# A change to a kernel

A Trainium2 kernel in raw Bass. Each change is traced through the code before it is run; then its result is given, and at the end why.

## The inputs

From the reference program:

~~~python
D_MODEL = 2048
BATCH = 1
SEQ = 256
DEPTH = 2
N_MIXERS = 3
EPS = 1e-6
SB_HEADS = 16
SB_HEAD_DIM = D_MODEL // SB_HEADS
SB_BLOCK = 128
GM_WIDTH = D_MODEL
GM_GROUPS = 16
GM_GROUP_DIM = GM_WIDTH // GM_GROUPS
GM_CHUNK = 128
RET_HEADS = 8
RET_QK_DIM = D_MODEL // RET_HEADS
RET_V_DIM = 2 * D_MODEL // RET_HEADS
RET_CHUNK = 128
ROPE_BASE = 10000.0
D_FF = -(-8 * D_MODEL // (3 * 256)) * 256
kernel_name = "hybrid_sb_gmlp_retention_trunk"
_drawn_inputs = setup_inputs
def setup_inputs(seed: int = 0) -> dict:
    key = jax.random.key(seed)
    ks = jax.random.split(key, 20)
    D, f32 = D_MODEL, jnp.float32
    n_sb = len(range(0, DEPTH, N_MIXERS))
    n_gm = len(range(1, DEPTH, N_MIXERS))
    n_ret = len(range(2, DEPTH, N_MIXERS))
    def w(k, shape, fan_in):
        return jax.random.normal(k, shape, f32) * (fan_in ** -0.5)
    def gain(k, shape):
        return 1.0 + 0.02 * jax.random.normal(k, shape, f32)
    return {
        "x": jax.random.normal(ks[0], (BATCH, SEQ, D), f32),
        "sb_norm": gain(ks[1], (n_sb, D)),
        "sb_w_qkv": w(ks[2], (n_sb, D, 3 * D), D),
        "sb_w_o": w(ks[3], (n_sb, D, D), D),
        "gm_norm": gain(ks[4], (n_gm, D)),
        "gm_w_in": w(ks[5], (n_gm, D, 2 * GM_WIDTH), D),
        "gm_v_norm": gain(ks[6], (n_gm, GM_WIDTH)),
        "gm_w_s": w(ks[7], (n_gm, GM_GROUPS, GM_CHUNK, GM_CHUNK), GM_CHUNK),
        "gm_b_s": 1.0 + 0.1 * jax.random.normal(ks[8], (n_gm, GM_GROUPS, GM_CHUNK), f32),
        "gm_w_o": w(ks[9], (n_gm, GM_WIDTH, D), GM_WIDTH),
        "ret_norm": gain(ks[10], (n_ret, D)),
        "ret_w_qkvg": w(ks[11], (n_ret, D, 6 * D), D),
        "ret_gn": gain(ks[12], (n_ret, 2 * D)),
        "ret_w_o": w(ks[13], (n_ret, 2 * D, D), 2 * D),
        "ffn_norm": gain(ks[14], (DEPTH, D)),
        "ffn_w_gate_up": w(ks[15], (DEPTH, D, 2 * D_FF), D),
        "ffn_w_down": w(ks[16], (DEPTH, D_FF, D), D_FF),
        "final_norm": gain(ks[17], (D,)),
    }
def setup_inputs(seed=0):
    import zlib
    import numpy as np
    out = dict(_drawn_inputs(seed))
    spreads = {}
    factors = {'sb_norm': 3.363,
     'gm_norm': 4.231,
     'gm_v_norm': 24.365,
     'ffn_norm': 3.083,
     'final_norm': 7.972,
     'gm_b_s': 2.741}
    for name, (base, spread) in spreads.items():
        noise = np.random.default_rng([zlib.crc32(name.encode()), seed]).standard_normal(out[name].shape)
        drawn = base * np.exp(spread * noise) if base else spread * noise
        out[name] = __import__('jax').numpy.asarray(drawn.astype(out[name].dtype))
    for name, factor in factors.items():
        out[name] = (out[name] * factor).astype(out[name].dtype)
    return out
~~~

## The kernel

This version passes the check below. Parts that the changes do not touch are left out, as marked.

~~~python
import concourse.bass as bass
from concourse import mybir
from contextlib import ExitStack
def hybrid_trunk(nc, x, sb_norm, sb_w_qkv, sb_w_o, gm_norm, gm_w_in, gm_v_norm, gm_w_s, gm_b_s, gm_w_o,
                 ffn_norm, ffn_w_gate_up, ffn_w_down, final_norm, out):
    f32 = mybir.dt.float32
    f32r = mybir.dt.float32r
    bf16 = mybir.dt.bfloat16
    ALU = mybir.AluOpType
    ACT = mybir.ActivationFunctionType
    AX = mybir.AxisListType
    P = 128
    Q = 32
    S, D = x.shape
    RT = S // P
    F = ffn_w_down.shape[1]
    CH = 512
    KD = D // P
    KF = F // P
    ND = D // CH
    NF = F // CH
    TC = CH // P
    A = (D - CH) // 2
    HEADS, DH = 16, D // 16
    HG = TC
    EPS = 1e-6
    SB_SCALE = float(DH) ** -0.5
    RING = 4
    LEAD = 3
    KP = 2
    PD = KD // KP
    PF = KF // KP
    assert PD % RING == 0 and 2 * PF % RING == 0
    AT_QKV = 0
    AT_SBO = AT_QKV + 3 * ND * PD
    AT_UP = [AT_SBO + ND * PD, 0]
    AT_DOWN = [AT_UP[0] + 2 * NF * PD, 0]
    AT_GMI = AT_DOWN[0] + ND * PF
    AT_GMO = AT_GMI + 2 * ND * PD
    AT_UP[1] = AT_GMO + ND * PD
    AT_DOWN[1] = AT_UP[1] + 2 * NF * PD
    PIECES = AT_DOWN[1] + ND * PF
    LATE = PD - TC // KP
    QK_FIRST = {15: (0, (0, 1)), 16: (0, (2, 3)), 17: (0, (4, 5)), 18: (0, (6, 7)), 19: (1, (0, 1)), 20: (1, (2,)),
                21: (1, (3, 4)), 22: (1, (5, 6)), 23: (1, (7,))}
    QK_ROUND = {PD * (1 + second) + 1 + n: (second, units) for second in range(2)
                for n, units in enumerate(((0, 1), (2,), (3,), (4,), (5,), (6,), (7,)))}
    PAIR = [(c, p) for ps in (range(LATE), range(LATE, PD)) for c in range(2) for p in ps]
    FIRST = PAIR + [(2, p) for p in range(PD)]
    SBO_PAIR = [(c, p) for c in range(2) for p in range(LATE)] + [(c, p) for p in range(LATE, PD) for c in range(2)]
    def half(v):
        return v % 2
    ctx = ExitStack()
    with ctx:
        def sb(name, shape, dt=f32):
            return ctx.enter_context(nc.sbuf_tensor(name, shape, dt))
        def sem(name):
            return ctx.enter_context(nc.semaphore(name))
        h = sb("h", [P, RT, D])
        xT = sb("xT", [P, KD, 2, S], f32r)
        xT_hi, xT_lo = xT[:, :, 0], xT[:, :, 1]
        raw = sb("raw", [P, RING, KP, CH])
        w_hi = sb("w_hi", [P, RING, KP, CH], f32r)
        w_lo = sb("w_lo", [P, RING, KP, CH], f32r)
# ... lines 65 to 85 left out
        HB = KF * S * 4
        def at(name, offset, shape, dt=f32):
            return nc.alloc_sbuf_tensor_at(name, shape, dt, offset=R0 + offset)
# ... lines 89 to 91 left out
        FREE = KD * S * 4
        CB = RT * CH * 4
# ... lines 94 to 98 left out
        ZW = 3 * P
        ZB = ZW * 4
# ... lines 101 to 113 left out
        acc = ctx.enter_context(nc.psum_tensor("acc", [P, 2 * RT * CH], f32))
        tp = [ctx.enter_context(nc.psum_tensor(f"tp{i}", [P, TC * S], f32)) for i in range(2)]
        raw_loaded = [sem(f"raw_loaded{i}") for i in range(RING)]
        hi_ready, lo_ready, used = sem("hi_ready"), sem("lo_ready"), sem("used")
# ... lines 118 to 121 left out
        x0_next_loaded, x0_rest_loaded, w0_half_loaded = sem("x0_next_loaded"), sem("x0_rest_loaded"), sem("w0_half_loaded")
        half_hi, half_lo, warm_filled = sem("half_hi"), sem("half_lo"), sem("warm_filled")
        n_turned = [sem(f"n{m}_turned") for m in range(4)]
        n_hi = [sem(f"n{m}_hi") for m in range(4)]
        n_lo = [sem(f"n{m}_lo") for m in range(4)]
# ... lines 127 to 151 left out
        out_r0, out_act, out_dve, stored = sem("out_r0"), sem("out_act"), sem("out_dve"), sem("stored")
        block = ctx.enter_context(nc.Block())
        def fills(base, it, per, p):
            return base // RING + it * (per // RING) + p // RING + 1
        def acc_at(chunk, rt):
            return acc[:, bass.ds(half(chunk) * (RT * CH) + rt * CH, CH)]
        def acc_both(chunk):
            return acc[:, bass.ds(half(chunk) * (RT * CH), RT * CH)].rearrange("p (r n) -> p r n", r=RT)
        def x_turned(k):
            return acc[:, RT * CH:RT * CH + S] if k == 1 else tp[half(k // TC)][:, k % TC * S:(k % TC + 1) * S]
        def tile(t, k):
            return t[:, bass.ds(k, 1), :].rearrange("p k t -> p (k t)")
        @block.sync
        def _(sp):
            def load_x(cs, done):
                sp.dma_start(h[:, :, cs], x[:, cs].rearrange("(r p) n -> p r n", p=P)).then_inc(done, 16)
            def load(base, it, per, p, src, k0):
                if not (base == 0 and isinstance(it, int) and it == 0 and p < RING):
                    sp.wait_ge(lo_ready, base + it * per + p - RING + 1)
                sp.dma_start(raw[:, p % RING], src[:, k0:k0 + KP, :]).then_inc(raw_loaded[p % RING], 16)
            qkv = sb_w_qkv[0].rearrange("(k p) n -> p k n", p=P)
            def first_round():
# ... lines 174 to 185 left out
            def qkv_body(j):
                for sec in range(3):
                    src = qkv[:, :, bass.ds(j * CH + sec * D, CH)]
                    for p in range(PD):
                        load(AT_QKV, j, 3 * PD, sec * PD + p, src, p * KP)
            def square(base, w, first=0):
                src = w.rearrange("(k p) n -> p k n", p=P)
                with sp.Fori(first, w.shape[1] // CH) as c:
                    for p in range(PD):
                        load(base, c, PD, p, src[:, :, bass.ds(c * CH, CH)], p * KP)
# ... lines 196 to 234 left out
        def _(pool):
            for t, v in ((ident[:, :], 0.0), (below[:, :], 1.0), (upto[:, :], 1.0), (stop[:, :], 1.0),
                         (minus_half[:, :], -0.5), (left[:, ZW:ZW + 2], 1.0), (probT[:, :], 0.0)):
                nc.gpsimd.memset(t, v).then_inc(consts_filled, 1)
            pool.wait_ge(consts_filled, 7)
            def select(t, op, fill, base, pattern, mul):
                return nc.gpsimd.affine_select(out=t, in_=t, compare_op=op, fill=fill, base=base, pattern=pattern,
                                               channel_multiplier=mul)
            select(ident[:, :], ALU.not_equal, 1.0, 0, [[-1, P]], 1).then_inc(consts_ready, 1)
            select(below[:, :], ALU.is_gt, 0.0, 0, [[-1, P]], 1).then_inc(consts_ready, 1)
            select(upto[:, :], ALU.is_ge, 0.0, 0, [[1, P]], -1).then_inc(consts_ready, 1)
            select(stop[:, 0:P], ALU.is_ge, 0.0, 0, [[1, P]], -1).then_inc(consts_ready, 1)
            select(stop[:, P:3 * P], ALU.is_ge, 0.0, -P, [[1, 2 * P]], -1).then_inc(consts_ready, 1)
            for m, src in enumerate((ffn_norm[0], gm_norm[0], ffn_norm[1])):
                nc.gpsimd.dma_start(rows[m * KD:(m + 1) * KD, :],
                                    src.rearrange("(k p) -> k p", p=P)).then_inc(rows_loaded, 16)
            nc.gpsimd.dma_start(rows[3 * KD:4 * KD, :], gm_b_s[0]).then_inc(rows_loaded, 16)
            def power(m):
                pool.wait_ge(n_total[m], 1)
                nc.gpsimd.tensor_tensor(out=rstd[:, m, :], in0=total[:, m, :], in1=minus_half[:, :],
                                        op=ALU.pow).then_inc(n_rstd[m], 1)
            power(0)
            nc.gpsimd.dma_start(gain_bc[:, :], gm_v_norm[0:1, :].to_broadcast([P, D])).then_inc(vgain_loaded, 16)
            power(1)
            pool.wait_ge(used, AT_GMI)
            nc.gpsimd.dma_start(ws_raw[:, :, :], gm_w_s[0].rearrange("g t s -> t g s")).then_inc(ws_loaded, 16)
            power(2)
            power(5)
            pool.wait_ge(vn_ready, RT)
            nc.gpsimd.dma_start(gain_bc[:, :], final_norm[0:1, :].to_broadcast([P, D])).then_inc(fgain_loaded, 16)
            power(3)
            for r in range(RT):
                pool.wait_ge(total_r[r], 1)
                nc.gpsimd.tensor_tensor(out=rstd[:, 4, r:r + 1], in0=total[:, 4, r:r + 1],
                                        in1=minus_half[:, r:r + 1], op=ALU.pow).then_inc(rstd_r[r], 1)
        @block.scalar
        def _(act):
            act.dma_start(rows_first[:, :], sb_norm[0].rearrange("(k p) -> k p", p=P)).then_inc(first_loaded, 16)
            act.dma_start(h[:, :, P:2 * P], x[:, P:2 * P].rearrange("(r p) n -> p r n", p=P)).then_inc(x0_next_loaded, 16)
            def split(base, it, per, p):
                act.wait_ge(raw_loaded[p % RING], 16 * fills(base, it, per, p))
                if not (base == 0 and isinstance(it, int) and it == 0 and p < RING):
                    act.wait_ge(used, base + it * per + p - RING + 1)
                nc.scalar.activation(w_hi[:, p % RING], raw[:, p % RING], ACT.Copy).then_inc(hi_ready, 1)
            def ahead(base, it, per, p):
                if not (base == AT_DOWN[1] and isinstance(it, int) and base + it * per + p + LEAD >= PIECES):
                    split(base, it, per, p + LEAD)
            def turned_gained(m, c, seen):
                act.wait_ge(n_turned[m], seen)
                for k in range(TC):
                    last = nc.scalar.activation(tile(xT_hi, c * TC + k),
                                                tp[0 if m or half(c) == 0 else 1][:, k * S:(k + 1) * S], ACT.Copy,
                                                scale=cols[:, bass.ds(c * TC + (m * KD + k), 1)])
                last.then_inc(n_hi[m], 1)
            def x_tiles_gained(ks, seen):
                act.wait_ge(n_turned[0], seen)
                for k in ks:
                    nc.scalar.activation(tile(xT_hi, k), x_turned(k), ACT.Copy,
                                         scale=cols[:, k:k + 1]).then_inc(n_hi[0], 1)
            def split_half(p, n, done):
                ks = slice(n * KP // 2, (n + 1) * KP // 2)
                nc.scalar.activation(w_hi[:, p, ks], raw[:, p, ks], ACT.Copy).then_inc(done, 1)
            def squares(m, c, src):
                for r in range(RT):
                    last = nc.scalar.activation(junk[:, r], src[:, r], ACT.Square,
                                                accum_out=sumsq[:, m, r, bass.ds(c, 1)])
                last.then_inc(n_sq[m], 1)
            def carry(which, m, c):
                act.wait_ge(res_ready[which], c + 1)
                nc.scalar.activation(h[:, :, bass.ds(c * CH, CH)], res[:, :, :], ACT.Copy)
                squares(m, c, res)
            def norm_chunk(which, m, c):
                carry(which, m, c)
                turned_gained(m, c, c + 1)
            def q_or_k(j, sec, dst, done, t_end):
                act.wait_ge(used, AT_QKV + j * (3 * PD) + t_end)
                if not isinstance(j, int):
                    act.wait_ge(qk_turned, j * 2 - 1 + sec)
                for r in range(RT):
                    last = nc.scalar.activation(dst[:, r], acc_at(j * 3 + sec, r), ACT.Copy, scale=rstd[:, 0, r:r + 1])
                last.then_inc(done, 1)
            def qkT_copy(g, second):
                act.wait_ge(qk_turned, g * 2 + (1 + second))
                nc.scalar.activation((kT if second else qT)[:, :, :], (k_t if second else q_t)[:, :, :],
                                     ACT.Copy).then_inc(qkT_ready, 1)
            def v_scaled(j):
                act.wait_ge(used, AT_QKV + j * (3 * PD) + 3 * PD)
                for r in range(RT):
                    last = nc.scalar.activation(v_f[:, r], acc_at(j * 3 + 2, r), ACT.Copy, scale=rstd[:, 0, r:r + 1])
                last.then_inc(v_out, 1)
            def sigmoids(g, i):
                act.wait_ge(z_ready, g * HG + (i + 1))
                nc.scalar.activation(keep[:, :], tp[0][:, 0:ZW], ACT.Sigmoid, scale=-SB_SCALE)
                nc.scalar.activation(take[:, :], tp[0][:, 0:ZW], ACT.Sigmoid, scale=SB_SCALE).then_inc(sig_ready, 1)
            def probT_copy(g, i):
                act.wait_ge(pT_turned, i + 1)
                nc.scalar.activation(probT[:, :], tp[0][:, CH:CH + ZW], ACT.Copy).then_inc(pT_ready, 1)
            def probT_blocks(g, i, sources):
                if 0 in sources:
# ... lines 334 to 344 left out
            def o_high(g, i):
                act.wait_ge(o_ready, g * HG + (i + 1))
                nc.scalar.activation(tile(hid_hi, g * HG + i), tp[1][:, (i % 2) * CH:(i % 2) * CH + S],
                                     ACT.Copy).then_inc(o_hi, 1)
# ... lines 349 to 361 left out
            act.wait_ge(w0_half_loaded, 16)
            split_half(0, 0, half_hi)
            act.wait_ge(rows_turned, 1)
            nc.scalar.activation(cols[:, 0:KD], tp[1][:, 0:KD], ACT.Copy).then_inc(cols_ready, 1)
            act.wait_ge(cols_ready, 1)
            x_tiles_gained((0,), 1)
            x_tiles_gained((1,), 2)
            act.wait_ge(raw_loaded[0], 16)
            split_half(0, 1, hi_ready)
            x_tiles_gained((2, 3), 3)
            act.wait_ge(raw_loaded[1], 16)
            split_half(1, 0, half_hi)
            split_half(1, 1, hi_ready)
            x_tiles_gained((4, 5), 4)
            split(AT_QKV, 0, 3 * PD, 2)
            x_tiles_gained((6, 7), 4)
            def qkv_round(j, with_attention):
                for t in range(3 * PD):
                    if not with_attention and t == 1:
                        x_tiles_gained(range(2 * TC, 3 * TC), 5)
                    ahead(AT_QKV, j, 3 * PD, t)
                    if not with_attention:
                        if t == 8:
                            x_tiles_gained(range(3 * TC, 4 * TC), 6)
                        if 3 <= t < 3 + ND:
                            c = t - 3
# ... lines 388 to 410 left out
            for s in range(2 * PD):
# ... lines 412 to 423 left out
                if s == 2 * PD - 1:
                    norm_chunk(0, 1, 0)
            def residual_rest(which, m, base, first):
                with act.Fori(first, ND) as c:
                    for p in range(PD):
                        ahead(base, c, PD, p)
                        if p == 1:
                            carry(which, m, c - 1)
                        if p == 6:
                            turned_gained(m, c - 1, c)
            residual_rest(0, 1, AT_SBO, 2)
            def gate_silu(layer, i, pieces=PD):
                act.wait_ge(used, AT_UP[layer] + pieces + i * (2 * PD))
                for r in range(RT):
                    last = nc.scalar.activation(gate[:, r], acc_at(0, r), ACT.Silu,
                                                scale=rstd[:, 1 + 2 * layer, r:r + 1])
                last.then_inc(gate_ready[layer], 1)
            def hidden_high(layer, i):
                act.wait_ge(f_turned[layer], i + 1)
                nc.scalar.activation(hid_hi[:, bass.ds(i * TC, TC), :],
                                     tp[1][:, :].rearrange("p (k t) -> p k t", k=TC), ACT.Copy).then_inc(f_hi[layer], 1)
            def ffn_up(layer):
                m = 1 + 2 * layer
# ... lines 447 to 464 left out
            for it in range(ND // 2):
                for t in range(2 * PF):
# ... lines 467 to 472 left out
                    if t % PF == 6 and c >= 0:
                        turned_gained(2, c, c + 1)
            def gelu(c, dst, pieces=PD):
                act.wait_ge(used, AT_GMI + pieces + c * PD)
                for r in range(RT):
                    last = nc.scalar.activation(dst[r], acc_at(c, r), ACT.Gelu_apprx_tanh, scale=rstd[:, 2, r:r + 1])
                last.then_inc(gelu_ready, 1)
# ... lines 480 to 495 left out
            def y_high(c):
                act.wait_ge(y_turned, c + 1)
                nc.scalar.activation(hid_hi[:, bass.ds(c * TC, TC), :],
                                     tp[0][:, :].rearrange("p (k t) -> p k t", k=TC), ACT.Copy).then_inc(y_hi, 1)
            def u_chunk(c, carried):
                for p in range(PD):
                    ahead(AT_GMI + ND * PD, c, PD, p)
                    if p == 6 and carried:
                        y_high(c - 1)
                    if p == PD - 1:
                        gelu(c + ND, [u_s[:, r] for r in range(RT)])
# ... lines 507 to 515 left out
            def mean_squares(r, c):
                return nc.scalar.activation(junk[:, r], h[:, r, c * CH:(c + 1) * CH], ACT.Square, scale=float(D) ** -0.5,
                                            accum_out=sumsq[:, 4, r, c:c + 1])
            def final_squares(c):
                act.wait_ge(res_ready[3], c + 1)
                for r in range(RT):
                    last = mean_squares(r, c)
                last.then_inc(n_sq[4], 1)
# ... lines 524 to 540 left out
        def _(dve):
            def split(base, it, per, p):
                dve.wait_ge(hi_ready, base + it * per + p + 1)
                nc.vector.tensor_tensor(w_lo[:, p % RING], raw[:, p % RING], w_hi[:, p % RING].bitcast(f32),
                                        ALU.subtract).then_inc(lo_ready, 1)
            def ahead(base, it, per, p):
                if not (base == AT_DOWN[1] and isinstance(it, int) and base + it * per + p + LEAD >= PIECES):
                    split(base, it, per, p + LEAD)
            def gained_low(m, c, seen):
                dve.wait_ge(n_hi[m], seen)
                for k in range(TC):
                    last = nc.vector.scalar_tensor_tensor(
                        out=tile(xT_lo, c * TC + k), in0=tp[0 if m or half(c) == 0 else 1][:, k * S:(k + 1) * S],
                        scalar=cols[:, bass.ds(c * TC + (m * KD + k), 1)], in1=tile(xT_hi, c * TC + k).bitcast(f32),
                        op0=ALU.mult, op1=ALU.subtract)
                last.then_inc(n_lo[m], 1)
            def x_tiles_low(ks):
                for k in ks:
                    dve.wait_ge(n_hi[0], k // 2 * 2 + 2 if k >= KP else k + 1)
                    nc.vector.scalar_tensor_tensor(
                        out=tile(xT_lo, k), in0=x_turned(k),
                        scalar=cols[:, k:k + 1], in1=tile(xT_hi, k).bitcast(f32), op0=ALU.mult,
                        op1=ALU.subtract).then_inc(n_lo[0], 1)
            def split_half(p, n, ready, seen, done):
                ks = slice(n * KP // 2, (n + 1) * KP // 2)
                dve.wait_ge(ready, seen)
                nc.vector.tensor_tensor(w_lo[:, p, ks], raw[:, p, ks], w_hi[:, p, ks].bitcast(f32),
                                        ALU.subtract).then_inc(done, 1)
            def turn_res(p, ready, seen, done):
                units = ((0, 1), (2,), (3,), (4,), (5,), (6, 7))[p] if p < 6 else ()
                if p == 0:
                    dve.wait_ge(ready, seen)
                for n in units:
                    for b in (2 * (n % 2), 2 * (n % 2) + 1):
                        a = n // 2
                        last = nc.vector.transpose(
                            tp[0][b * Q:(b + 1) * Q, :].rearrange("p (k r q t) -> p k r q t", k=TC, r=RT, q=4)[:, :, :, a],
                            res[a * Q:(a + 1) * Q, :, :].rearrange("p r (k q c) -> p k r q c", k=TC, q=4)[:, :, :, b])
                if p == 5:
                    last.then_inc(done, 1)
            def mean_square(m, seen):
                dve.wait_ge(n_sq[m], seen)
                nc.vector.tensor_reduce(out=total[:, m, :], in_=sumsq[:, m], op=ALU.add, axis=AX.X).then_inc(n_step[m], 1)
                dve.wait_ge(n_step[m], 1)
                nc.vector.tensor_scalar(total[:, m, :], total[:, m, :], 1.0 / D, EPS, ALU.mult,
                                        ALU.add).then_inc(n_total[m], 1)
            def add_residual(which, chunk, seen, dst):
                dve.wait_ge(used, seen)
                nc.vector.tensor_tensor(dst, acc_both(chunk), h[:, :, bass.ds(chunk * CH, CH)],
                                        ALU.add).then_inc(res_ready[which], 1)
            def turn_x(c, units):
                if 0 in units:
                    dve.wait_ge(x_loaded[c], 16)
                    dve.wait_ge(n_lo[0], TC * (c - 1))
                for n in units:
                    for b in (2 * (n % 2), 2 * (n % 2) + 1):
                        a = n // 2
                        last = nc.vector.transpose(
                            tp[c % 2][b * Q:(b + 1) * Q, :].rearrange("p (k r q t) -> p k r q t", k=TC, r=RT,
                                                                       q=4)[:, :, :, a],
                            h[a * Q:(a + 1) * Q, :, c * CH:(c + 1) * CH].rearrange("p r (k q c) -> p k r q c", k=TC,
                                                                                   q=4)[:, :, :, b])
                if 7 in units:
                    last.then_inc(n_turned[0], 1)
            def turn_qk(j, second, units):
                src, dst, ready = (k_s, k_t, k_out) if second else (q_s, q_t, q_out)
                if 0 in units:
                    dve.wait_ge(ready, j + 1)
                for n in units:
                    for b in (2 * (n % 2), 2 * (n % 2) + 1):
                        a = n // 2
                        last = nc.vector.transpose(
                            dst[b * Q:(b + 1) * Q, :, :].rearrange("p k (r q t) -> p k r q t", r=RT, q=4)[:, :, :, a],
                            src[a * Q:(a + 1) * Q, :, :].rearrange("p r (k q c) -> p k r q c", k=TC, q=4)[:, :, :, b])
                if 7 in units:
                    last.then_inc(qk_turned, 1)
            def break_stick(g, i):
                n = g * HG + (i + 1)
                dve.wait_ge(sig_ready, n)
                nc.vector.tensor_tensor_scan(left[:, ZW - 1::-1], keep[:, ZW - 1::-1], stop[:, ZW - 1::-1], 1.0,
                                             ALU.mult, ALU.max).then_inc(scan_ready, 1)
                dve.wait_ge(scan_ready, n)
                nc.vector.tensor_tensor(prob[:, :], take[:, :], left[:, 1:ZW + 1], ALU.mult).then_inc(prod_ready, 1)
                dve.wait_ge(prod_ready, n)
                for b in (0, 2):
                    last = nc.vector.tensor_tensor(prob[:, b * P:(b + 1) * P], prob[:, b * P:(b + 1) * P], below[:, :],
                                                   ALU.mult)
                last.then_inc(prob_ready, 1)
            def turn_blocks(g, i):
                dve.wait_ge(prob_ready, g * HG + (i + 1))
                if i:
                    dve.wait_ge(pT_ready, g * HG + i)
                nc.vector.transpose(prob_blk[:, :], prob[:, :]).then_inc(blocks_turned, 1)
            def o_low(g, i):
                dve.wait_ge(o_hi, g * HG + (i + 1))
                nc.vector.tensor_tensor(tile(hid_lo, g * HG + i), tp[1][:, (i % 2) * CH:(i % 2) * CH + S],
                                        tile(hid_hi, g * HG + i).bitcast(f32), ALU.subtract).then_inc(o_lo, 1)
            def attention(g, t):
                for i in range(HG):
                    if t == 5 + 4 * i:
                        break_stick(g, i)
                        turn_blocks(g, i)
                for i in range(HG):
                    if t == 9 + 4 * i:
                        o_low(g, i)
            nc.vector.memset(junk[:, :, :], 0.0).then_inc(warm_filled, 1)
            split_half(0, 0, half_hi, 1, half_lo)
            dve.wait_ge(cols_ready, 1)
            x_tiles_low((0, 1))
            split_half(0, 1, hi_ready, 1, lo_ready)
            x_tiles_low((2, 3))
            split_half(1, 0, half_hi, 2, half_lo)
            split_half(1, 1, hi_ready, 2, lo_ready)
            x_tiles_low((4, 5))
            split(AT_QKV, 0, 3 * PD, 2)
            x_tiles_low((6, 7))
            dve.wait_ge(consts_ready, 5)
            def qkv_round(j, with_attention):
                for t in range(3 * PD):
                    if t == 1 and not with_attention:
                        x_tiles_low(range(2 * TC, 3 * TC))
                    ahead(AT_QKV, j, 3 * PD, t)
                    if not with_attention:
# ... lines 664 to 678 left out
            for s in range(2 * PD):
# ... lines 680 to 688 left out
                if s == 2 * PD - 1:
                    gained_low(1, 0, 1)
                    dve.wait_ge(n_sq[1], 1)
                    add_residual(0, 1, AT_SBO + 2 * PD, res[:, :, :])
            def residual_rest(which, m, base, first):
                with dve.Fori(first, ND) as c:
                    for p in range(PD):
                        ahead(base, c, PD, p)
                        turn_res(p, res_ready[which], c, n_turned[m])
                        if p == 7:
                            gained_low(m, c - 1, c)
                        if p == PD - 1:
                            dve.wait_ge(n_sq[m], c)
                            add_residual(which, c, base + PD + c * PD, res[:, :, :])
            residual_rest(0, 1, AT_SBO, 2)
            def up_out(layer, i):
                dve.wait_ge(used, AT_UP[layer] + 2 * PD + i * (2 * PD))
                dve.wait_ge(gate_ready[layer], i + 1)
                for r in range(RT):
                    last = nc.vector.scalar_tensor_tensor(
                        out=res[:, r], in0=acc_at(1, r), scalar=rstd[:, 1 + 2 * layer, r:r + 1], in1=gate[:, r],
                        op0=ALU.mult, op1=ALU.mult)
                last.then_inc(f_res[layer], 1)
            def turn_hidden(layer, i, n):
                if n == 0:
                    dve.wait_ge(f_res[layer], i + 1)
                for b in (2 * (n % 2), 2 * (n % 2) + 1):
                    a = n // 2
                    last = nc.vector.transpose(
                        tp[1][b * Q:(b + 1) * Q, :].rearrange("p (k r q t) -> p k r q t", k=TC, r=RT, q=4)[:, :, :, a],
                        res[a * Q:(a + 1) * Q, :, :].rearrange("p r (k q c) -> p k r q c", k=TC, q=4)[:, :, :, b])
                if n == 7:
                    last.then_inc(f_turned[layer], 1)
            def hidden_low(layer, i):
                dve.wait_ge(f_hi[layer], i + 1)
                ks = bass.ds(i * TC, TC)
                nc.vector.tensor_tensor(hid_lo[:, ks, :], tp[1][:, :].rearrange("p (k t) -> p k t", k=TC),
                                        hid_hi[:, ks, :].bitcast(f32), ALU.subtract).then_inc(f_lo[layer], 1)
# ... lines 727 to 764 left out
            def v_stats(c):
                dve.wait_ge(gelu_ready, c + 1)
                for r in range(RT):
                    last = nc.vector.bn_stats(tile(stats[:, r], c), vn[:, r, bass.ds(c * CH, CH)])
                last.then_inc(stats_ready, 1)
# ... lines 770 to 780 left out
            def turn_ws(n):
                a, b = n // 4, n % 4
                last = nc.vector.transpose(wsT[b * Q:(b + 1) * Q, :, a * Q:(a + 1) * Q],
                                           ws_raw[a * Q:(a + 1) * Q, :, b * Q:(b + 1) * Q])
                if n == 15:
                    last.then_inc(wsT_ready, 1)
# ... lines 787 to 793 left out
            def norm_v(r):
                dve.wait_ge(n_rstd[5], 1)
                nc.vector.tensor_scalar(vn[:, r], vn[:, r], moments[:, r, 0:1], rstd[:, 5, r:r + 1], ALU.subtract,
                                        ALU.mult).then_inc(vn_step, 1)
                dve.wait_ge(vn_step, r + 1)
                nc.vector.tensor_tensor(vn[:, r], vn[:, r], gain_bc[:, :], ALU.mult).then_inc(vn_ready, 1)
            def ws_mask(c):
                for g in range(TC):
                    last = nc.vector.tensor_tensor(ws_cur[:, g], tile(wsT, c * TC + g), upto[:, :], ALU.mult)
                last.then_inc(ws_cur_ready, 1)
            def gated(c):
                dve.wait_ge(mixed_ready, c + 1)
                dve.wait_ge(gelu_ready, c + (ND + 1))
                for r in range(RT):
                    for g in range(TC):
                        cs = slice(g * P, (g + 1) * P)
                        last = nc.vector.scalar_tensor_tensor(
                            out=res[:, r, cs], in0=tp[1][:, r * CH + g * P:r * CH + (g + 1) * P],
                            scalar=cols[:, bass.ds(c * TC + (4 * KD + g), 1)], in1=u_s[:, r, cs],
                            op0=ALU.add, op1=ALU.mult)
                last.then_inc(y_ready, 1)
            def y_low(c):
                dve.wait_ge(y_hi, c + 1)
                ks = bass.ds(c * TC, TC)
                nc.vector.tensor_tensor(hid_lo[:, ks, :], tp[0][:, :].rearrange("p (k t) -> p k t", k=TC),
                                        hid_hi[:, ks, :].bitcast(f32), ALU.subtract).then_inc(y_lo, 1)
# ... lines 820 to 855 left out
            def part_mean_square():
                nc.vector.tensor_reduce(out=total[:, 4, :], in_=sumsq[:, 4, :, 0:ND - 1], op=ALU.add,
                                        axis=AX.X).then_inc(part_step, 1)
                dve.wait_ge(part_step, 1)
                nc.vector.tensor_scalar(total[:, 4, :], total[:, 4, :], EPS, None, ALU.add).then_inc(part_ready, 1)
            def gain_final(c):
                dve.wait_ge(n_sq[4], c + 1)
                for r in range(RT):
                    last = nc.vector.tensor_tensor(h[:, r, c * CH:(c + 1) * CH], h[:, r, c * CH:(c + 1) * CH],
                                                   gain_bc[:, c * CH:(c + 1) * CH], ALU.mult)
                last.then_inc(gained, 1)
# ... lines 867 to 881 left out
            def last_add(r):
                nc.vector.tensor_tensor(h[:, r, last_cs], acc_at(ND - 1, r), h[:, r, last_cs],
                                        ALU.add).then_inc(res_ready[3], 1)
                dve.wait_ge(res_ready[3], ND + r)
                nc.vector.tensor_tensor(res[:, r], h[:, r, last_cs], gain_bc[:, last_cs],
                                        ALU.mult).then_inc(last_gained, 1)
            def last_rstd(r):
                dve.wait_ge(n_sq[4], ND + r)
                nc.vector.tensor_tensor(total[:, 4, r:r + 1], sumsq[:, 4, r, ND - 1:ND], total[:, 4, r:r + 1],
                                        ALU.add).then_inc(total_r[r], 1)
                dve.wait_ge(rstd_r[r], 1)
            def scaled(dst, src, r):
                return nc.vector.tensor_scalar(dst, src, rstd[:, 4, r:r + 1], None, ALU.mult)
            dve.wait_ge(part_ready, 1)
# ... lines 896 to 901 left out
            scaled(h[:, 0, last_cs], res[:, 0], 0).then_inc(out_r0, 1)
            dve.wait_ge(used, PIECES)
            last_add(1)
            last_rstd(1)
            scaled(h[:, 1, 0:A // 3], h[:, 1, 0:A // 3], 1).then_inc(out_dve, 1)
            scaled(h[:, 1, A // 3:A], h[:, 1, A // 3:A], 1).then_inc(out_dve, 1)
            dve.wait_ge(last_gained, 2)
            scaled(h[:, 1, last_cs], res[:, 1], 1).then_inc(out_dve, 1)
        @block.tensor
        def _(pe):
            def piece(base, it, per, p, chunk, k0, K, hi, lo, first=False):
                if first and p < 2:
                    pe.wait_ge(half_lo, p + 1)
                elif first:
                    pe.wait_ge(lo_ready, base + it * per + p + 1)
                else:
                    pe.wait_ge(hi_ready, base + it * per + p + 1)
                    for k in range(KP):
                        kt = k0 + k
                        for r in range(RT):
                            rs = slice(r * P, (r + 1) * P)
                            for part in (hi, lo):
                                nc.tensor.matmul(acc_at(chunk, r), part[:, kt, rs], w_hi[:, p % RING, k],
                                                 start=(kt == 0 and part is hi), stop=False)
                    pe.wait_ge(lo_ready, base + it * per + p + 1)
                    for k in range(KP):
                        kt = k0 + k
                        for r in range(RT):
                            last = nc.tensor.matmul(acc_at(chunk, r), hi[:, kt, r * P:(r + 1) * P],
                                                    w_lo[:, p % RING, k], start=False, stop=(kt == K - 1))
                    last.then_inc(used, 1)
                    return
                for k in range(KP):
                    kt = k0 + k
                    if first:
                        if p < 2 and k == KP // 2:
                            pe.wait_ge(lo_ready, p + 1)
                        pe.wait_ge(n_lo[0], kt + 1)
                    for r in range(RT):
                        rs = slice(r * P, (r + 1) * P)
                        dst = acc_at(chunk, r)
                        nc.tensor.matmul(dst, hi[:, kt, rs], w_hi[:, p % RING, k], start=(kt == 0), stop=False)
                        nc.tensor.matmul(dst, hi[:, kt, rs], w_lo[:, p % RING, k], start=False, stop=False)
                        last = nc.tensor.matmul(dst, lo[:, kt, rs], w_hi[:, p % RING, k], start=False,
                                                stop=(kt == K - 1))
                last.then_inc(used, 1)
            def turn(dst, src):
                for k in range(TC):
                    for r in range(RT):
                        last = nc.tensor.transpose(dst[:, k * S + r * P:k * S + (r + 1) * P],
                                                   src[:, r, k * P:(k + 1) * P], ident[:, :])
                return last
            def turn_rows(dst, src, n):
                nc.tensor.transpose(dst, src[:, :], ident[0:n, 0:n]).then_inc(rows_turned, 1)
            def turn_x(c):
                pe.wait_ge(x_loaded[c], 16)
                if c == 1:
                    pe.wait_ge(cols_ready, 1)
                if c >= 2:
                    pe.wait_ge(n_lo[0], TC * (c - 1))
                turn(tp[c % 2], h[:, :, c * CH:(c + 1) * CH]).then_inc(n_turned[0], 1)
            def turn_x0(ks, loaded):
                pe.wait_ge(loaded, 16)
                for k in ks:
                    for r in range(RT):
                        last = nc.tensor.transpose(x_turned(k)[:, r * P:(r + 1) * P],
                                                   h[:, r, k * P:(k + 1) * P], ident[:, :])
                last.then_inc(n_turned[0], 1)
            def warm_up(n):
                pe.wait_ge(warm_filled, 1)
                for _ in range(n):
                    nc.tensor.matmul(acc[:, 0:CH], junk[:, 0, 0:P], junk[:, 0, :], start=True, stop=True)
            def first_products(k, part, weight):
                for r in range(RT):
                    last = nc.tensor.matmul(acc_at(0, r), part[:, k, r * P:(r + 1) * P], weight[:, 0, k],
                                            start=(k == 0 and part is xT_hi and weight is w_hi), stop=False)
                return last
            def first_piece():
                pe.wait_ge(half_hi, 1)
                pe.wait_ge(n_hi[0], 1)
                first_products(0, xT_hi, w_hi)
                turn_x0((1,), x0_next_loaded)
                pe.wait_ge(half_lo, 1)
                first_products(0, xT_hi, w_lo)
                pe.wait_ge(n_lo[0], 1)
                first_products(0, xT_lo, w_hi)
                pe.wait_ge(hi_ready, 1)
                pe.wait_ge(n_hi[0], 2)
                first_products(1, xT_hi, w_hi)
                turn_x0((2, 3), x0_rest_loaded)
                pe.wait_ge(lo_ready, 1)
                first_products(1, xT_hi, w_lo)
                pe.wait_ge(n_lo[0], 2)
                first_products(1, xT_lo, w_hi).then_inc(used, 1)
            def scores(g, i):
                if i == 0:
                    pe.wait_ge(qkT_ready, g * 2 + 2)
                    pe.wait_ge(v_out, g + 1)
                else:
                    pe.wait_ge(sig_ready, g * HG + i)
                for r in range(RT):
                    keys = (r + 1) * P
                    dst = tp[0][:, r * P:r * P + keys]
                    rs = slice(r * P, (r + 1) * P)
                    last = nc.tensor.matmul(dst, qT[:, i, rs], kT[:, i, 0:keys], start=True, stop=True)
                last.then_inc(z_ready, 1)
            def turn_prob(g, i):
                pe.wait_ge(prob_ready, g * HG + (i + 1))
                if i:
                    pe.wait_ge(pT_ready, g * HG + i)
                for b in range(3):
                    last = nc.tensor.transpose(tp[0][:, CH + b * P:CH + (b + 1) * P], prob[:, b * P:(b + 1) * P],
                                               ident[:, :])
                last.then_inc(pT_turned, 1)
            def values(g, i):
                pe.wait_ge(pT_ready, g * HG + (i + 1))
                if i >= 2:
                    pe.wait_ge(o_lo, g * HG + (i - 1))
                o = tp[1][:, (i % 2) * CH:(i % 2) * CH + S]
                hs = slice(i * P, (i + 1) * P)
                for n, (dst, cs) in enumerate(((o, slice(0, 2 * P)), (o[:, P:2 * P], slice(2 * P, 3 * P)))):
                    last = nc.tensor.matmul(dst, v_f[:, n, hs], probT[:, cs], start=(n == 0), stop=(n == 1))
                last.then_inc(o_ready, 1)
            def attention(g, t):
                for i in range(HG):
                    if t == 5 + 4 * i:
                        scores(g, i)
                for i in range(HG):
                    if t == 9 + 4 * i:
                        values(g, i)
            def first_round():
                for t, (sec, p) in enumerate(FIRST):
                    if sec == 2 and p == 0:
                        pe.wait_ge(q_out, 1)
                    if t == 0:
                        first_piece()
                    else:
                        piece(AT_QKV, 0, 3 * PD, t, sec, p * KP, KD, xT_hi, xT_lo, first=sec == 0)
                    if t < 2:
                        turn_x(1 + t)
                    if t == 5:
                        pe.wait_ge(rows_loaded, 4 * 16)
                        turn_rows(tp[0][:, 0:4 * KD], rows, 4 * KD)
            def qkv_round(j):
                for sec in range(3):
                    for p in range(PD):
                        t = sec * PD + p
                        if p == 0:
                            pe.wait_ge((k_out, v_out, q_out)[sec], j + (1 if sec == 2 else 0))
                        piece(AT_QKV, j, 3 * PD, t, j * 3 + sec, p * KP, KD, xT_hi, xT_lo)
                        attention(j - 1, t)
# ... lines 1053 to 1079 left out
            pe.wait_ge(res_ready[0], 1)
            turn(tp[0], res).then_inc(n_turned[1], 1)
            def residual_rest(which, base, hi, lo, first):
                with pe.Fori(first, ND) as c:
                    for p in range(PD):
                        piece(base, c, PD, p, c, p * KP, KD, hi, lo)
                    pe.wait_ge(res_ready[which], c)
            residual_rest(0, AT_SBO, hid_hi, hid_lo, 2)
            def ffn_up(layer, which):
                m = 1 + 2 * layer
                for t, (sec, p) in enumerate(PAIR):
                    if sec == 0 and p * KP % TC == 0:
                        pe.wait_ge(n_lo[m], p * KP // TC + 1)
                    if sec == 1 and p == 0:
                        pe.wait_ge(res_ready[which], ND)
# ... lines 1095 to 1115 left out
            for t, (c, p) in enumerate(PAIR):
                if c == 0 and p * KP % TC == 0:
                    pe.wait_ge(n_lo[2], p * KP // TC + 1)
                if c == 1 and p == 0:
                    pe.wait_ge(res_ready[1], ND)
                piece(AT_GMI, 0, 2 * PD, t, c, p * KP, KD, xT_hi, xT_lo)
            with pe.Fori(2, ND) as c:
                pe.wait_ge(gelu_ready, c - 1)
                for p in range(PD):
                    piece(AT_GMI, c, PD, p, c, p * KP, KD, xT_hi, xT_lo)
            def u_chunk(c, first):
                pe.wait_ge(gelu_ready, c + (ND - 1))
                for p in range(PD):
# ... lines 1129 to 1142 left out
            for p in range(PD):
# ... lines 1144 to 1146 left out
                if p == 1:
                    pe.wait_ge(y_ready, ND)
                    turn(tp[0], res).then_inc(y_turned, 1)
            pe.wait_ge(gelu_ready, 2 * ND)
            residual_rest(2, AT_GMO, hid_hi, hid_lo, 1)
            ffn_up(1, 2)
            ROWWISE = 2 * PF - RING
# ... lines 1154 to 1166 left out
            for r in range(RT):
                rs = slice(r * P, (r + 1) * P)
                dst = acc_at(1, r)
                for t in range(ROWWISE, 2 * PF):
                    if r == 0:
                        pe.wait_ge(lo_ready, AT_DOWN[1] + it * (2 * PF) + t + 1)
                    for k in range(KP):
                        kt = (t - PF) * KP + k
# ... lines 1175 to 1178 left out
                    if r == RT - 1:
                        last.then_inc(used, 1)
                    elif t == 2 * PF - 1:
                        last.then_inc(first_rows, 1)
_INS = ["x", "sb_norm", "sb_w_qkv", "sb_w_o", "gm_norm", "gm_w_in", "gm_v_norm", "gm_w_s", "gm_b_s", "gm_w_o",
        "ffn_norm", "ffn_w_gate_up", "ffn_w_down", "final_norm"]
def kernel(**inputs):
# ... lines 1186 to 1191 left out
    for name in _INS:
# ... lines 1193 to 1198 left out
        args.append(nc.dram_tensor(f"in_{name}", a.shape, _mybir.dt.from_np(a.dtype), kind="ExternalInput").ap())
    rows, width = arrays["in_x"].shape
    out = nc.dram_tensor("out_0", (rows, width), _mybir.dt.float32, kind="ExternalOutput").ap()
# ... lines 1202 to 1205 left out
~~~

## The check

Each version is built for the chip and then run in the instruction-level simulator with its race detector on. The run must end, and the outputs must be finite and agree with the reference within bounds. A version can fail by a data race, a semaphore race, a deadlock, NaN or inf, wrong values, a read of memory that it has not written, or a refusal by the build. The simulator fills memory that was never written with NaN and refuses most reads of bytes that still belong to an earlier tile.

## Change 1, to the kernel above

~~~diff
--- before.py
+++ after.py
@@ -368,10 +368,11 @@
             x_tiles_gained((1,), 2)
             act.wait_ge(raw_loaded[0], 16)
             split_half(0, 1, hi_ready)
-            x_tiles_gained((2, 3), 3)
             act.wait_ge(raw_loaded[1], 16)
             split_half(1, 0, half_hi)
+            x_tiles_gained((2,), 3)
             split_half(1, 1, hi_ready)
+            x_tiles_gained((3,), 3)
             x_tiles_gained((4, 5), 4)
             split(AT_QKV, 0, 3 * PD, 2)
             x_tiles_gained((6, 7), 4)
@@ -556,7 +557,7 @@
                 last.then_inc(n_lo[m], 1)
             def x_tiles_low(ks):
                 for k in ks:
-                    dve.wait_ge(n_hi[0], k // 2 * 2 + 2 if k >= KP else k + 1)
+                    dve.wait_ge(n_hi[0], k + 1 if k < TC else k // 2 * 2 + 2)
                     nc.vector.scalar_tensor_tensor(
                         out=tile(xT_lo, k), in0=x_turned(k),
                         scalar=cols[:, k:k + 1], in1=tile(xT_hi, k).bitcast(f32), op0=ALU.mult,
@@ -648,9 +649,10 @@
             dve.wait_ge(cols_ready, 1)
             x_tiles_low((0, 1))
             split_half(0, 1, hi_ready, 1, lo_ready)
-            x_tiles_low((2, 3))
             split_half(1, 0, half_hi, 2, half_lo)
+            x_tiles_low((2,))
             split_half(1, 1, hi_ready, 2, lo_ready)
+            x_tiles_low((3,))
             x_tiles_low((4, 5))
             split(AT_QKV, 0, 3 * PD, 2)
             x_tiles_low((6, 7))
@@ -910,40 +912,22 @@
         @block.tensor
         def _(pe):
             def piece(base, it, per, p, chunk, k0, K, hi, lo, first=False):
-                if first and p < 2:
-                    pe.wait_ge(half_lo, p + 1)
-                elif first:
-                    pe.wait_ge(lo_ready, base + it * per + p + 1)
-                else:
-                    pe.wait_ge(hi_ready, base + it * per + p + 1)
-                    for k in range(KP):
-                        kt = k0 + k
-                        for r in range(RT):
-                            rs = slice(r * P, (r + 1) * P)
-                            for part in (hi, lo):
-                                nc.tensor.matmul(acc_at(chunk, r), part[:, kt, rs], w_hi[:, p % RING, k],
-                                                 start=(kt == 0 and part is hi), stop=False)
-                    pe.wait_ge(lo_ready, base + it * per + p + 1)
-                    for k in range(KP):
-                        kt = k0 + k
-                        for r in range(RT):
-                            last = nc.tensor.matmul(acc_at(chunk, r), hi[:, kt, r * P:(r + 1) * P],
-                                                    w_lo[:, p % RING, k], start=False, stop=(kt == K - 1))
-                    last.then_inc(used, 1)
-                    return
+                pe.wait_ge(hi_ready, base + it * per + p + 1)
                 for k in range(KP):
                     kt = k0 + k
                     if first:
-                        if p < 2 and k == KP // 2:
-                            pe.wait_ge(lo_ready, p + 1)
                         pe.wait_ge(n_lo[0], kt + 1)
                     for r in range(RT):
                         rs = slice(r * P, (r + 1) * P)
-                        dst = acc_at(chunk, r)
-                        nc.tensor.matmul(dst, hi[:, kt, rs], w_hi[:, p % RING, k], start=(kt == 0), stop=False)
-                        nc.tensor.matmul(dst, hi[:, kt, rs], w_lo[:, p % RING, k], start=False, stop=False)
-                        last = nc.tensor.matmul(dst, lo[:, kt, rs], w_hi[:, p % RING, k], start=False,
-                                                stop=(kt == K - 1))
+                        for part in (hi, lo):
+                            nc.tensor.matmul(acc_at(chunk, r), part[:, kt, rs], w_hi[:, p % RING, k],
+                                             start=(kt == 0 and part is hi), stop=False)
+                pe.wait_ge(lo_ready, base + it * per + p + 1)
+                for k in range(KP):
+                    kt = k0 + k
+                    for r in range(RT):
+                        last = nc.tensor.matmul(acc_at(chunk, r), hi[:, kt, r * P:(r + 1) * P],
+                                                w_lo[:, p % RING, k], start=False, stop=(kt == K - 1))
                 last.then_inc(used, 1)
             def turn(dst, src):
                 for k in range(TC):
@@ -971,28 +955,33 @@
                 pe.wait_ge(warm_filled, 1)
                 for _ in range(n):
                     nc.tensor.matmul(acc[:, 0:CH], junk[:, 0, 0:P], junk[:, 0, :], start=True, stop=True)
-            def first_products(k, part, weight):
+            def early_products(p, k, part, weight):
+                kt = p * KP + k
                 for r in range(RT):
-                    last = nc.tensor.matmul(acc_at(0, r), part[:, k, r * P:(r + 1) * P], weight[:, 0, k],
-                                            start=(k == 0 and part is xT_hi and weight is w_hi), stop=False)
+                    last = nc.tensor.matmul(acc_at(0, r), part[:, kt, r * P:(r + 1) * P], weight[:, p, k],
+                                            start=(kt == 0 and part is xT_hi and weight is w_hi), stop=False)
                 return last
-            def first_piece():
-                pe.wait_ge(half_hi, 1)
-                pe.wait_ge(n_hi[0], 1)
-                first_products(0, xT_hi, w_hi)
-                turn_x0((1,), x0_next_loaded)
-                pe.wait_ge(half_lo, 1)
-                first_products(0, xT_hi, w_lo)
-                pe.wait_ge(n_lo[0], 1)
-                first_products(0, xT_lo, w_hi)
-                pe.wait_ge(hi_ready, 1)
-                pe.wait_ge(n_hi[0], 2)
-                first_products(1, xT_hi, w_hi)
-                turn_x0((2, 3), x0_rest_loaded)
-                pe.wait_ge(lo_ready, 1)
-                first_products(1, xT_hi, w_lo)
-                pe.wait_ge(n_lo[0], 2)
-                first_products(1, xT_lo, w_hi).then_inc(used, 1)
+            def early_piece(p):
+                pe.wait_ge(half_hi, p + 1)
+                pe.wait_ge(n_hi[0], p * KP + 1)
+                early_products(p, 0, xT_hi, w_hi)
+                if p == 0:
+                    turn_x0((1,), x0_next_loaded)
+                if p == 1:
+                    turn_x(1)
+                pe.wait_ge(half_lo, p + 1)
+                early_products(p, 0, xT_hi, w_lo)
+                pe.wait_ge(n_lo[0], p * KP + 1)
+                early_products(p, 0, xT_lo, w_hi)
+                pe.wait_ge(hi_ready, p + 1)
+                pe.wait_ge(n_hi[0], p * KP + 2)
+                early_products(p, 1, xT_hi, w_hi)
+                if p == 0:
+                    turn_x0((2, 3), x0_rest_loaded)
+                pe.wait_ge(lo_ready, p + 1)
+                early_products(p, 1, xT_hi, w_lo)
+                pe.wait_ge(n_lo[0], p * KP + 2)
+                early_products(p, 1, xT_lo, w_hi).then_inc(used, 1)
             def scores(g, i):
                 if i == 0:
                     pe.wait_ge(qkT_ready, g * 2 + 2)
@@ -1033,12 +1022,12 @@
                 for t, (sec, p) in enumerate(FIRST):
                     if sec == 2 and p == 0:
                         pe.wait_ge(q_out, 1)
-                    if t == 0:
-                        first_piece()
+                    if t < 2:
+                        early_piece(t)
                     else:
                         piece(AT_QKV, 0, 3 * PD, t, sec, p * KP, KD, xT_hi, xT_lo, first=sec == 0)
-                    if t < 2:
-                        turn_x(1 + t)
+                    if t == 1:
+                        turn_x(2)
                     if t == 5:
                         pe.wait_ge(rows_loaded, 4 * 16)
                         turn_rows(tp[0][:, 0:4 * KD], rows, 4 * KD)
~~~

### Trace

1. Hunks.
- H1 (ACT): `x_tiles_gained((2, 3), 3)` becomes tile 2 after `split_half(1, 0, half_hi)` and tile 3 after `split_half(1, 1, hi_ready)`; touches n_hi[0], half_hi, hi_ready, raw_loaded[1].
- H2 (DVE): the n_hi[0] threshold in `x_tiles_low` is `k + 1` for k < 4, pairwise above.
- H3 (DVE): the same interleave for xT_lo; half_lo, lo_ready, n_lo[0].
- H4 (PE): `piece` has one path; `first` only adds `wait_ge(n_lo[0], kt + 1)`.
- H5 (PE): `first_piece` becomes `early_piece(p)` for p = 0, 1, with `turn_x(1)` inside p = 1.
- H6 (PE): t = 0, 1 use `early_piece`; `turn_x(2)` follows t = 1.

2. Constants. S=256, RT=2, CH=512, TC=4, KD=16, KP=2, PD=8, LATE=6. FIRST runs (0,0)..(0,5), (1,0)..(1,5), (0,6), (0,7), (1,6), (1,7), then section 2. A bank is 512 fp32. `x_turned(k)`: k=0 is tp[0][0:256], bank A of tp[0]; k=1 is acc[1024:1280], acc bank 2; k=2, 3 are tp[0][512:768] and [768:1024], both bank B of tp[0]; k=4, 5 are bank A of tp[1]; k=6, 7 bank B of tp[1]. The old threshold for k ≥ 2 was pairwise (k=2 and 3 both waited for 4), so DVE entered a bank only after ACT had finished both tiles in it.

3. New order on ACT. split(0,0): half_hi=1. cols copy. Tile 0: n_hi=1. Tile 1: n_hi=2. split(0,1): hi_ready=1. raw_loaded[1]. split(1,0): half_hi=2. Tile 2 (n_turned≥3): n_hi=3. split(1,1): hi_ready=2. Tile 3: n_hi=4. Tiles 4, 5 (n_turned≥4): n_hi=6. split of piece 2: hi_ready=3. Tiles 6, 7: n_hi=8. The totals equal those of the passing order.

4. New order on DVE. half_lo=1. Tile 0 (n_hi≥1), tile 1 (n_hi≥2): n_lo=2. lo_ready=1. split(1,0) (half_hi≥2): half_lo=2. Tile 2 (n_hi≥3): n_lo=3. split(1,1) (hi_ready≥2): lo_ready=2. Tile 3 (n_hi≥4): n_lo=4. Tiles 4, 5 wait for 6; tiles 6, 7 wait for 8; k=15 waits for 16. Each threshold covers the ACT write of `tile(xT_hi, k)` that DVE reads, since n_hi=k+1 comes from that activation itself.

5. Does the PE order deadlock? n_turned[0]=1 is not raised by a printed call; lines 1053 to 1079 are left out. early_piece(0): n_turned=2 after `turn_x0((1,), ...)`, 3 after `turn_x0((2, 3), ...)`; it ends with used=1. early_piece(1): half_hi≥2 needs only raw_loaded[1], whose load has no wait for p < RING as `load` is printed (the body of SP's first_round is left out). n_hi≥3 needs n_turned≥3, already raised. `turn_x(1)` waits x_loaded[1] and cols_ready, then n_turned=4. half_lo≥2, n_lo≥3, hi_ready≥2, n_hi≥4, lo_ready≥2, n_lo≥4 all come from instructions in steps 3 and 4 that need at most n_turned≥3. used=2. `turn_x(2)` waits n_lo≥4, n_turned=5. ACT tiles 4, 5 need 4, raised earlier. No cycle appears.

6. Later pieces. t=2: hi_ready≥3 needs ACT tiles 4, 5 and raw_loaded[2]; the used wait is skipped for p < RING. n_lo≥5, 6 need n_hi≥6, and lo_ready≥3 comes after tiles 4, 5 on DVE. t=3: hi_ready≥4 comes from `ahead` at t=0, with no used wait; n_lo≥8 needs n_hi≥8. t=4: hi_ready≥5 needs ACT tiles 8 to 11 (n_turned≥5) and used≥1. t=13, (0,7): kt=14, 15 wait for n_lo≥15, 16; the source of n_turned=6 is in left-out DVE lines, unchanged. For `first` pieces the hi matmuls now need hi_ready, a weaker condition than the former lo_ready, so they block no longer than before. Removed waits: half_lo for p < 2 and lo_ready at k=1 reappear in early_piece(1); lo_ready for p ≥ 2 stands before the w_lo loop.

7. Reads by PE. In `piece`, xT_hi[kt] is covered through n_lo≥kt+1, because the DVE instruction that raised it waited on n_hi. In early_piece(1): xT_hi[2] by n_hi≥3, w_hi[:,1,0] by half_hi≥2, w_lo[:,1,0] by half_lo≥2, xT_lo[2] by n_lo≥3, w_hi[:,1,1] by hi_ready≥2, w_lo[:,1,1] by lo_ready≥2, xT_lo[3] by n_lo≥4. Each byte has its writer named in steps 3 and 4. `weight[:, p, k]` uses slot p, equal to p % RING. Operands, dtypes and engines are as before.

8. Accumulation. start is set only for kt=0 with xT_hi and w_hi, once per row bank acc_at(0,0), acc_at(0,1). For section 1, t=6, kt=0 sets start on banks 2 and 3; tile 1 in bank 2 was read by then (n_lo≥2 long passed). All three products per kt remain. stop falls on kt=15 in the last loop. `used` sits on the last matmul; the Trainium skill, "TensorE: Matmul & The Clock Gate", states that matmuls complete in program order, so the increment covers the piece.

9. PE transposes against readers. `turn_x(1)` writes both banks of tp[1] after cols_ready≥1, the completion of ACT's read of tp[1][:, 0:KD]; ACT and DVE touch tp[0] at that time. `turn_x(2)` overwrites tp[0] after n_lo≥4, which implies n_hi≥4, so all reads of tiles 0, 2, 3 are complete. Both close on printed waits.

10. Do ACT and DVE meet in bank B of tp[0]? DVE reads tile 2, tp[0][512:768], after `n_hi[0] ≥ 3`. ACT reads tile 3, tp[0][768:1024], after `act.wait_ge(n_turned[0], 3)`, met long before, with only split(1,1) in between. That split reads SBUF, and its printed waits are none beyond raw_loaded[1]. ACT waits on no n_lo, half_lo or lo_ready value before tile 3, and DVE's tile 2 does not wait for n_hi≥4. So nothing orders the DVE read of tile 2 against the ACT read of tile 3. All 128 partitions are used by both. The Trainium skill, "PSUM — Partial Sum Buffer", states that two different engines on one bank and quadrant collide, a ScalarE read with a VectorE read included, even at disjoint columns. The old threshold 4 for k=2 was the wait that kept them apart; H2 lowers it to 3. Whether they overlap in time depends on the length of split(1,1) and DVE's split(1,0), but the missing order holds on every schedule.

11. Base bank alignment. acc is 2048 fp32 per partition (4 banks) and each tp 1024 (2 banks): 8 KiB + 4 KiB + 4 KiB = 16 KiB, all of PSUM, so the bank boundaries of step 2 are exact. The remaining pairs: tile 0 and tile 1 lie in different banks; DVE's tile 3 (n_hi≥4) follows both ACT reads of bank B; tiles 4 to 15 keep pairwise waits.

12. Weighing. Counts, data dependences, accumulation flags and liveness close as far as the printed lines show. One fault remains: the unordered VectorE read of tile 2 and ScalarE read of tile 3 in one PSUM bank. The Trainium skill does not say whether the simulator flags a read against a read; the check lists a PSUM bank conflict as a data race, and the passing code spent a wait and a separate bank for tile 1 to avoid this case. The forecast is a bank conflict reported by the race detector, with a pass as the alternative if reads are not compared.

Verdict before the run: it fails with a data race (chance of passing: 33 in 100).

### Result

The version failed with a data race.

~~~text
PsumBankConflict: PSUM bank conflict (core 0): DVE READ(tp0) and the earlier Activation READ(tp0) both use PSUM bank 5, partitions 0-31, and nothing orders them: the earlier instruction is Activation instruction #11 and engine DVE is only synchronized with Activation instructions through #9.
Prior Instruction I-1814 : ACT Activation wait:S[n0_turned]>=3 out=[dt.float32r@xT_set+1536:[[8192, 128], [1, 256]]] in=[dt.float32@tp0_set+768:[[1024, 128], [1, 256]], 0, dt.float32@cols_set+3:[[80, 128], [1, 1]], 0] func=ActivationFunctionType.Copy  update:S[n0_hi]++1
Current Instruction I-3939 : DVE TensorScalarPtr wait:S[n0_hi]>=3 out=[dt.float32r@xT_set+1280:[[8192, 128], [1, 256]]] in=[dt.float32@tp0_set+512:[[1024, 128], [1, 256]], dt.float32@cols_set+2:[[80, 128], [1, 1]], dt.float32@xT_set+1024:[[8192, 128], [1, 256]]] op0=AluOpType.mult reverse0=False op1=AluOpType.subtract reverse1=False apply_transpose=False is_tensor_scalar_addr=False is_scalar_tensor_tensor=True is_tensor_tensor_scan=False negate_second_output=False  update:S[n0_lo]++1
~~~

## Trying a fix

Step 10 found this: I-3939 is DVE's tile 2 read at tp0+512 behind `n0_hi`≥3, I-1814 ACT's tile 3 read at tp0+768, both in bank 5. A repair can order them; an ACT wait for n_lo[0]≥3 does so and keeps the interleave.

~~~diff
--- before.py
+++ after.py
@@ -373,4 +373,5 @@
             x_tiles_gained((2,), 3)
             split_half(1, 1, hi_ready)
+            act.wait_ge(n_lo[0], 3)
             x_tiles_gained((3,), 3)
             x_tiles_gained((4, 5), 4)
~~~

ACT's tile 3 now follows DVE's tile 2, and DVE's tile 3 still follows n_hi[0]≥4, so bank 5 has one reader at a time. The new wait closes no cycle: DVE reaches tile 2 with n_hi≥3, half_hi≥2 and hi_ready≥1, all raised earlier by ACT. No count changes. The remaining risk is a second fault in the reordered PE pieces or in left-out lines; the traced counts make a pass likely. Chance of passing: 88 in 100.

The patched version passed the check.

The pass confirms that ACT's wait for `n_lo[0]` ≥ 3 supplies the order which was missing; the patched version was not run on a chip. The patch cures the fault. It gives up some overlap: ACT's read of tile 3, and the ACT work behind it, can no longer run beside DVE's work up to and including tile 2. Another place is the threshold in `x_tiles_low`, set back to 4 for k=2.

## Why change 1 failed

The rule comes from the Trainium skill, "PSUM — Partial Sum Buffer": two different engines must not access one bank and quadrant at once, a ScalarE read against a VectorE read included, even at disjoint columns. Before the change, `k // 2 * 2 + 2` made DVE wait for 4 at k=2, after both ACT reads.

A chip would be harmed whenever the reads overlap in time: the page reports a `PSUM_COLLISION` error, status 1004, and mostly wrong read data.

The trace in hindsight. Step 10 decided it: it named the pair of reads that the message prints. One statement is false: step 12 says that the check lists a PSUM bank conflict as a data race, while the check as printed names a data race and no bank conflict; only the result classes it so. The result settles the doubt of step 12: the race detector does compare a read with a read across engines. It also agrees with step 11's bank boundaries, the second bank of tp[0] coming after acc's four banks and the first of tp[0]. Step 5 rested on left-out lines for n_turned[0]=1 and SP's `first_round`; step 6 for n_turned[0]=6 and the calls of `qkv_round` on ACT and DVE, whose `ahead` calls are printed. The trace named no second fault, and the patched version showed none.

To carry over. When a change lowers or moves a wait between two engines that access PSUM, map each tile to its 2 KiB bank and its quadrants, and check that the wait covers every earlier access of the other engine to that bank and quadrant, not only the write of the data consumed, or that another wait orders the rest. Reads at disjoint columns of one bank and quadrant need the order too.
